# A change to a kernel

A Trainium2 kernel in raw Bass. Each change is traced through the code before it is run; then its result is given, and at the end why.

## The inputs

From the reference program:

~~~python
D_MODEL = 1024
BATCH = 1
SEQ = 2048
DEPTH = 1
CHUNK = 64
N_MIXERS = 4
HEAD_DIM = 64
N_HEADS = D_MODEL // HEAD_DIM
MIX_WIDTH = N_HEADS * HEAD_DIM
A_KV_HEADS = 2
A_WINDOW = 128
A_WINDOW_CHUNKS = A_WINDOW // CHUNK
B_QBLOCK = 128
C_KERNEL = 31
C_CHANNELS = MIX_WIDTH
D_PREV_CHUNKS = 8
D_BAND = D_PREV_CHUNKS + 1
D_MAX_REL = 128
D_REL_SIZE = (CHUNK - 1) + D_MAX_REL + 1
N_MEM = 256
MEM_HEADS = 4
MEM_WIDTH = MEM_HEADS * HEAD_DIM
BRANCH_WIDTH = MIX_WIDTH + MEM_WIDTH
EPS = 1e-6
NEG = -1e30
A_IN = N_HEADS * HEAD_DIM + 2 * A_KV_HEADS * HEAD_DIM
B_IN = 3 * MIX_WIDTH + N_HEADS
C_IN = 2 * C_CHANNELS
D_IN = 3 * MIX_WIDTH
MIXER_IN = (A_IN, B_IN, C_IN, D_IN)
kernel_name = 'hybrid_streaming_encoder_block'
_drawn_inputs = setup_inputs
def setup_inputs(seed: int = 0) -> dict:
    key = jax.random.key(seed)
    ks = jax.random.split(key, 26)
    f32 = jnp.float32
    def nrm(k, shape, scale):
        return jax.random.normal(k, shape, f32) * scale
    def gain(k, shape):
        return 1.0 + 0.1 * jax.random.normal(k, shape, f32)
    nA, nB, nC, nD = (len(range(m, DEPTH, N_MIXERS)) for m in range(N_MIXERS))
    def cols(m):
        return MIXER_IN[m] + MEM_WIDTH + BRANCH_WIDTH
    return {
        'x': nrm(ks[0], (BATCH, SEQ, D_MODEL), 1.0),
        'mem': nrm(ks[1], (BATCH, N_MEM, D_MODEL), 1.0),
        'norm_g': gain(ks[2], (DEPTH, D_MODEL)),
        'mem_q_norm_g': gain(ks[3], (DEPTH, HEAD_DIM)),
        'w_out': nrm(ks[4], (DEPTH, BRANCH_WIDTH, D_MODEL), BRANCH_WIDTH ** -0.5),
        'a_w_in': nrm(ks[5], (nA, D_MODEL, cols(0)), D_MODEL ** -0.5),
        'a_q_norm_g': gain(ks[6], (nA, HEAD_DIM)),
        'a_k_norm_g': gain(ks[7], (nA, HEAD_DIM)),
        'a_sink': nrm(ks[8], (nA, N_HEADS), 0.5),
        'b_w_in': nrm(ks[9], (nB, D_MODEL, cols(1)), D_MODEL ** -0.5),
        'b_f_bias': 1.0 + 0.5 * jax.random.normal(ks[10], (nB, N_HEADS), f32),
        'b_q_norm_g': gain(ks[11], (nB, HEAD_DIM)),
        'b_k_norm_g': gain(ks[12], (nB, HEAD_DIM)),
        'c_w_in': nrm(ks[13], (nC, D_MODEL, cols(2)), D_MODEL ** -0.5),
        'c_pw_bias': nrm(ks[14], (nC, 2 * C_CHANNELS), 0.02),
        'c_dw_w': nrm(ks[15], (nC, C_KERNEL, C_CHANNELS), C_KERNEL ** -0.5),
        'c_dw_bias': nrm(ks[16], (nC, C_CHANNELS), 0.02),
        'c_ln_g': gain(ks[17], (nC, C_CHANNELS)),
        'c_ln_b': nrm(ks[18], (nC, C_CHANNELS), 0.02),
        'd_w_in': nrm(ks[19], (nD, D_MODEL, cols(3)), D_MODEL ** -0.5),
        'd_q_norm_g': gain(ks[20], (nD, HEAD_DIM)),
        'd_k_norm_g': gain(ks[21], (nD, HEAD_DIM)),
        'd_rel_bias': nrm(ks[22], (nD, N_HEADS, D_REL_SIZE), 0.5),
        'mem_norm_g': gain(ks[23], (D_MODEL,)),
        'mem_w_kv': nrm(ks[24], (D_MODEL, 2 * MEM_WIDTH), D_MODEL ** -0.5),
        'mem_k_norm_g': gain(ks[25], (HEAD_DIM,)),
    }
def setup_inputs(seed=0):
    import zlib
    import numpy as np
    out = dict(_drawn_inputs(seed))
    spreads = {}
    factors = {'mem_q_norm_g': 8.0,
     'a_q_norm_g': 4.417,
     'a_k_norm_g': 4.775,
     'a_sink': 64.0,
     'mem_norm_g': 8.0,
     'mem_k_norm_g': 8.0}
    for name, (base, spread) in spreads.items():
        noise = np.random.default_rng([zlib.crc32(name.encode()), seed]).standard_normal(out[name].shape)
        drawn = base * np.exp(spread * noise) if base else spread * noise
        out[name] = __import__('jax').numpy.asarray(drawn.astype(out[name].dtype))
    for name, factor in factors.items():
        out[name] = (out[name] * factor).astype(out[name].dtype)
    return out
~~~

## The kernel

This version passes the check below. Parts that the changes do not touch are left out, as marked.

~~~python
from contextlib import ExitStack
import concourse.bass as bass
from concourse import mybir
F32 = mybir.dt.float32
F32R = mybir.dt.float32r
BF16 = mybir.dt.bfloat16
ALU = mybir.AluOpType
ACT = mybir.ActivationFunctionType
AX = mybir.AxisListType
P = 128
D_MODEL, SEQ, N_MEM = 1024, 2048, 256
HD = 64
CHUNK = 64
N_HEADS, KV_HEADS, MEM_HEADS = 16, 2, 4
EPS = 1e-6
BLOCK = 512
BLOCKS = SEQ // BLOCK
TILES = BLOCK // P
KT = D_MODEL // P
YT = (N_HEADS + MEM_HEADS) // 2
PAIRS = N_HEADS // 2
CPB = BLOCK // CHUNK
BIG = 3.0e38
A_KV, A_Q0, A_Q1 = 0, 8, 16
G_0, G_1, G_2 = 24, 28, 36
O_0, O_1 = 44, 54
STEPS = 64
LEAD = 3
WRING = 4
YRING = 3
UNITS = STEPS // 2
A_ENDS = (7, 15, 23)
G_ENDS = {27: (0, 2), 35: (2, 4), 43: (6, 4)}
O_ENDS = {53: 0, 63: 1}
FINALS = (*A_ENDS, *G_ENDS, *O_ENDS)
PRO_CHUNKS = KT
MEM_UNITS = 8
WIN_UNITS = 16
N_UNITS = MEM_UNITS + WIN_UNITS
T_LAG, PV_LAG = 2, 3
SLOTS = {}
for i in range(MEM_UNITS + PV_LAG):
    SLOTS[2 * 13 + 2 * i] = (0, MEM_UNITS, i)
for i in range(WIN_UNITS + PV_LAG):
    SLOTS[2 * 28 + round(i * 31 / (WIN_UNITS + PV_LAG - 1))] = (MEM_UNITS, WIN_UNITS, i)
def stage(half_step, lag):
    if half_step not in SLOTS:
        return []
    first, units, i = SLOTS[half_step]
    return [first + i - lag] if 0 <= i - lag < units else []
MEM_UNIT = ((0, 0), (1, 0), (1, 1), (0, 1), (2, 0), (3, 0), (3, 1), (2, 1))
PT_SLOT = [(0, 1, 2, 1)[u % 4] if u < MEM_UNITS else u % 2 for u in range(N_UNITS)]
PV_UNITS = [u for u in range(N_UNITS) if u >= MEM_UNITS or u % 2 == 1]
MEM_PVS = MEM_UNITS // 2
TP_AT = {(23, 1): ("r", 0, 0)}
# ... lines 56 to 58 left out
for hs in SLOTS:
    for u in stage(hs, T_LAG):
        TP_AT[(hs // 2, 2 * (hs % 2) + 1)] = ("p", u, 0)
TP_ORDER = sorted(TP_AT)
TP_INDEX = {key: i for i, key in enumerate(TP_ORDER)}
TP_OF = {TP_AT[key]: TP_INDEX[key] for key in TP_ORDER}
TP_HI = {}
for key in TP_ORDER:
    if TP_AT[key][0] == "p":
        TP_HI[key] = len(TP_HI)
PRO_TP = 2
X_SPLIT = {46 + 2 * k: k for k in range(KT)}
X_SQUARE = {2: 0, 3: 1, 4: 2, 5: 3}
Y_GATE = {38: 0, 39: 1, **{42 + k: k for k in range(2, YT)}}
def banks(n):
    return sum(2 if e == 27 else 4 for e in FINALS if e <= n)
def bank_free(n, t):
    return {A_KV: ("o_done", t - 3), A_Q0: ("u_raw", t + 1), A_Q1: ("u_raw", 4 + t + 1), G_0: ("u_raw", 8 + t + 1),
            G_1: ("g_raw", t + 1) if t < 2 else ("u_raw", 8 + t + 1), G_2: ("g_raw", 2 + t + 1),
            O_0: ("g_raw", 6 + t + 1), O_1: ("o_done", t + 1)}[n]
class Count:
    def __init__(self, sem, per, base):
        self.sem, self.per, self.base = sem, per, base
    def at(self, turn, n):
        return turn * self.per + (self.base + n)
def encoder_layer(nc, x, xT, mem, memT, w_in, w_gate0, w_out, w_kv, norm_gains, gains, sink, ident_d, alibi, out):
    ctx = ExitStack()
    with ctx:
        def sb(name, shape, dt=F32):
            return ctx.enter_context(nc.sbuf_tensor(name, shape, dt))
        def count(name, per, base):
            return Count(ctx.enter_context(nc.semaphore(name)), per, base)
        raw = sb("raw", [P, 2, 1024])
        ws = sb("w_split", [P, WRING, 2, 512], F32R)
        xnT = sb("xnT", [P, 2, KT, BLOCK], F32R)
        xraw = sb("xraw", [P, 2, 512])
# ... lines 95 to 106 left out
        pT = sb("pT", [P, 3, 2, 512], F32R)
        y = sb("y", [P, YT, BLOCK])
        gate = sb("gate", [P, YT, BLOCK])
        ys = sb("y_split", [P, YRING, 2, BLOCK], F32R)
        res = sb("res", [P, TILES, 512])
        bias = sb("alibi_sb", [P, 3, PAIRS, P])
# ... lines 113 to 123 left out
        uss = sb("uss", [P, TILES, 8])
        uvar = sb("uvar", [P, TILES, 8])
        ur = sb("ur", [P, TILES, 8])
        nmax = sb("nmax", [P, 3, 4])
        dsk = sb("dsk", [P, 3, 4])
        esk = sb("esk", [P, 3, 4])
        den = sb("den", [P, 3, 4])
        dtot = sb("dtot", [P, 3, 4])
        rinv = sb("rinv", [P, 3, 4])
        acc = [ctx.enter_context(nc.psum_tensor(f"acc{i}", [P, 512], F32)) for i in range(TILES)]
        tp = [ctx.enter_context(nc.psum_tensor(f"tp{i}", [P, 512], F32)) for i in range(2)]
        sc = ctx.enter_context(nc.psum_tensor("sc", [P, 512], F32))
        yb = ctx.enter_context(nc.psum_tensor("yb", [P, 512], F32))
        raw_full = [count(f"raw_full{i}", 16 * UNITS // 2, 16) for i in range(2)]
        w_hi = count("w_hi", STEPS, PRO_CHUNKS)
        w_lo = count("w_lo", STEPS, PRO_CHUNKS)
        step_done = count("step_done", STEPS - len(FINALS), PRO_CHUNKS - 2)
        acc_done = count("acc_done", 30, 4)
        nat_full = [count(f"nat_full{i}", 16, 16) for i in range(TILES)]
        xraw_full = [count(f"xraw_full{i}", 64, 0) for i in range(2)]
        xT_full = [count(f"xT_full{i}", 0, 16) for i in range(4)]
        memT_full = [count(f"memT_full{i}", 0, 16) for i in range(4)]
        mem_full = [count(f"mem_full{i}", 0, 16) for i in range(2)]
        kv_full = [count(f"kv_full{i}", 0, 16) for i in range(2)]
        x_hi = count("x_hi", KT, 2 * KT)
        x_lo = count("x_lo", KT, 2 * KT)
        x_sq = count("x_sq", 4, 2)
        x_var = count("x_var", 4, 2)
        x_r = count("x_r", 4, 2)
        r_diag = count("r_diag", 1, 0)
        u_raw = count("u_raw", 12, 2)
# ... lines 155 to 162 left out
        halo = count("halo", 1, 1)
        tp_full = count("tp_full", len(TP_ORDER), PRO_TP)
        tp_hi = count("tp_hi", len(TP_HI), 0)
        tp_free = count("tp_free", len(TP_ORDER), PRO_TP)
        sc_full = count("sc_full", N_UNITS, 0)
        sc_neg = count("sc_neg", N_UNITS, 0)
# ... lines 169 to 172 left out
        p_norm = count("p_norm", N_UNITS, 0)
        y_full = count("y_full", len(PV_UNITS), 0)
        y_half = count("y_half", len(PV_UNITS), 0)
        y_free = count("y_free", len(PV_UNITS), 0)
        g_raw = count("g_raw", YT, 0)
        g_th = count("g_th", YT, 0)
        g_done = count("g_done", YT, 0)
        y_prod = count("y_prod", YT, 0)
        y_hi = count("y_hi", 2 * YT, 0)
        y_lo = count("y_lo", 2 * YT, 0)
        res_full = count("res_full", 32, 0)
        o_done = count("o_done", 8, 4)
        stored = count("stored", 128, 64)
        gx_full = count("gx_full", 0, 16)
        bias_full = count("bias_full", 0, 48)
        const = count("const", 0, 48)
        ready = count("ready", 0, 0)
        def step_over(b, n):
            if n in FINALS or n == -1:
                return acc_done, acc_done.at(b, banks(n))
            return step_done, step_done.at(b, sum(m not in FINALS for m in range(n + 1)))
        block = ctx.enter_context(nc.Block())
        def w_unit(u):
            if u < 12:
                return w_in[u // 4, :, (u % 4) * 1024:(u % 4 + 1) * 1024]
            if u < 14:
                return w_gate0[:, (u - 12) * 1024:(u - 11) * 1024]
            if u < 22:
                return w_in[3 + (u - 14) // 4, :, ((u - 14) % 4) * 1024:((u - 14) % 4 + 1) * 1024]
            return w_out[(u - 22) // 5, :, ((u - 22) % 5) * 1024:((u - 22) % 5 + 1) * 1024]
        def x_tok(t):
            return y[:, 2 * t:2 * t + 2, :].rearrange("p a b -> p (a b)")
        def mem_tok(t):
            return (u_tok[:, 2:4, :], y[:, 8:10, :])[t].rearrange("p a b -> p (a b)")
        def mem_feat(k):
            return (xraw[:, k // 2, :] if k < 4 else gate[:, 6 + k // 2, :])[:, (k % 2) * 256:(k % 2 + 1) * 256]
        def kv_unit(u):
            return raw[:, u, :] if u < 2 else res[:, 2 * (u - 2):2 * (u - 1), :].rearrange("p a b -> p (a b)")
        def kv_chunk(c):
            return kv_unit(c // 2)[:, (c % 2) * 512:(c % 2 + 1) * 512]
        def kv_landed(c):
            return raw_full[c // 2] if c < 4 else kv_full[c // 2 - 2]
        y_lows = xraw[:, 0, :]
        def heads(ap):
            return ap.rearrange("p (h d) -> p h d", d=HD)
        def raw_chunk(c):
            return raw[:, (c // 2) % 2, (c % 2) * 512:(c % 2 + 1) * 512]
        @block.sync
        def _(sp):
            def load(dst, src, signal):
                sp.dma_start(dst, src).then_inc(signal.sem, 16)
            for i in range(2):
                load(xraw[:, i, :], memT[:, i * 512:(i + 1) * 512], memT_full[i])
# ... lines 226 to 231 left out
                load(kv_unit(2 + i), w_kv[:, (2 + i) * 1024:(3 + i) * 1024], kv_full[i])
            for dst, src in ((ident[:], ident_d), (gn[:], gains), (snk[:], sink)):
                load(dst, src, const)
            for i in range(4):
                load(gate[:, 2 * i:2 * i + 2, :].rearrange("p a b -> p (a b)"),
                     xT[0, :, i * 1024:(i + 1) * 1024], xT_full[i])
                if i < 2:
                    sp.wait_ge(w_lo.sem, 2 * i + 2)
                    load(raw[:, i, :], w_unit(i), raw_full[i])
            for t in range(TILES):
                load(x_tok(t), x[t * P:(t + 1) * P, :], nat_full[t])
            for i in range(3):
                load(bias[:, i], alibi[:, i], bias_full)
            with sp.Fori(0, BLOCKS) as b:
                for u in range(UNITS):
                    sp.wait_ge(w_lo.sem, w_lo.at(b, 2 * u + 2))
                    sp.dma_start(raw[:, u % 2, :], w_unit((u + 2) % UNITS)).then_inc(raw_full[u % 2].sem, 16)
                    if u >= 22 and (u - 22) < KT:
                        k = u - 22
                        sp.wait_ge(x_lo.sem, x_lo.at(b, k - 1))
                        if k == 0:
                            sp.wait_ge(y_free.sem, y_free.at(b, len(PV_UNITS)))
                        sp.dma_start(xraw[:, k % 2, :], xT[bass.ds(b + 1, 1), :, k * 512:(k + 1) * 512].rearrange(
                            "a p n -> (a p) n")).then_inc(xraw_full[k % 2].sem, 16)
                    if u in (23, 30):
                        o = (23, 30).index(u)
                        sp.wait_ge(stored.sem, stored.at(b, 64 * o))
                        sp.dma_start(res[:], x[bass.ds(b * BLOCK, BLOCK), o * 512:(o + 1) * 512].rearrange(
                            "(t p) n -> p t n", p=P)).then_inc(res_full.sem, 16)
                    if u == UNITS - 1:
                        sp.wait_ge(y_lo.sem, y_lo.at(b, 2 * YT))
                        for t in range(TILES):
                            sp.dma_start(x_tok(t), x[bass.ds(b * BLOCK + (BLOCK + t * P), P), :]).then_inc(
                                nat_full[t].sem, 16)
                    if u in (28, 31):
                        o = (28, 31).index(u)
                        for t in range(TILES):
                            sp.wait_ge(o_done.sem, o_done.at(b, 4 * o + t + 1))
                            sp.dma_start(out[bass.ds(b * BLOCK + t * P, P), o * 512:(o + 1) * 512],
                                         res[:, t, :]).then_inc(stored.sem, 16)
            sp.wait_ge(stored.sem, stored.at(BLOCKS, 0))
            for i in range(2):
                sp.wait_ge(raw_full[i].sem, raw_full[i].at(BLOCKS, 16))
            for t in range(TILES):
                sp.wait_ge(nat_full[t].sem, nat_full[t].at(BLOCKS, 0))
        @block.gpsimd
        def _(pool):
            pool.memset(zeros[:], 0.0).then_inc(ready.sem, 1)
            pool.memset(half[:], -0.5).then_inc(ready.sem, 1)
            pool.memset(kTe[:, 0, 1, :], 0.0).then_inc(ready.sem, 1)
            pool.memset(ones[:], 1.0).then_inc(ready.sem, 1)
            pool.sem_inc(stored.sem, 64)
            pool.sem_inc(o_done.sem, 4)
            def power(out_, in_):
                return pool.tensor_tensor(out_, in_, half[:, 0:in_.shape[1]], ALU.pow)
            def x_power(col, val):
                pool.wait_ge(x_var.sem, val)
                power(xr[:, col:col + 1], xvar[:, col:col + 1]).then_inc(x_r.sem, 1)
            pool.wait_ge(ready.sem, 4)
            x_power(4, 1)
            x_power(5, 2)
            for t in range(2):
                pool.wait_ge(u_var.sem, t + 1)
                power(ur[:, t, 0:4], uvar[:, t, 0:4]).then_inc(u_r.sem, 1)
            with pool.Fori(0, BLOCKS) as b:
                for n in range(STEPS):
                    for u in stage(2 * n, 1) + stage(2 * n + 1, 1):
                        pool.wait_ge(p_rinv.sem, p_rinv.at(b, u + 1))
                        segs = 2 if u < MEM_UNITS else 4
                        pv = ps[:, u % 3, :].rearrange("p (s k) -> p s k", s=segs)
                        pool.tensor_tensor(pv, pv, rinv[:, u % 3, 0:segs].unsqueeze(2).to_broadcast(
                            [P, segs, 512 // segs]), ALU.mult).then_inc(p_norm.sem, 1)
                    for s, e in enumerate(A_ENDS):
                        if n in (e + 1, e + 2):
                            for t in (2 * (n - e - 1), 2 * (n - e - 1) + 1):
                                pool.wait_ge(u_var.sem, u_var.at(b, 4 * s + t + 1))
                                power(ur[:, t, :], uvar[:, t, :]).then_inc(u_r.sem, 1)
                    if n in X_SQUARE:
                        k = X_SQUARE[n]
                        x_power(k, x_var.at(b, k + 1))
                    if n in Y_GATE:
                        k = Y_GATE[n]
                        pool.wait_ge(y_free.sem, y_free.at(b, MEM_PVS if k < 2 else len(PV_UNITS)))
                        pool.wait_ge(g_done.sem, g_done.at(b, k + 1))
                        pool.tensor_tensor(y[:, k, :], y[:, k, :], gate[:, k, :], ALU.mult).then_inc(y_prod.sem, 1)
        @block.scalar
        def _(act):
            def hi_of_chunk(c, src, landed, how_many, over):
                act.wait_ge(landed.sem, how_many)
                if over is not None:
                    act.wait_ge(over[0].sem, over[1])
                act.activation(ws[:, c % WRING, 0, :], src, ACT.Copy).then_inc(w_hi.sem, 1)
            def x_square(col, src, landed, how_many, before):
                act.wait_ge(landed.sem, how_many)
                if before is not None:
                    act.wait_ge(x_sq.sem, before)
                act.activation(tmp[:].rearrange("p a b -> p (a b)"), src, ACT.Square, scale=D_MODEL ** -0.5,
                               accum_out=xss[:, col:col + 1]).then_inc(x_sq.sem, 1)
            def x_hi_part(k, cols, src, g, wait, value):
                act.wait_ge(wait.sem, value)
                return act.activation(xnT[:, 0, k, cols], src, ACT.Copy, scale=gx[:, g, k:k + 1])
            def kv_hi(c):
                over = None if c < 4 else (acc_done, 2) if c == 7 else (step_done, c - 3)
                hi_of_chunk(c, kv_chunk(c), kv_landed(c), 16, over)
# ... lines 336 to 345 left out
            for t in range(2):
                act.wait_ge(acc_done.sem, t + 1)
                act.activation(u_tok[:, t, 0:256], acc[t][:, 0:256], ACT.Copy, scale=xr[:, 4 + t:5 + t]).then_inc(u_raw.sem, 1)
                act.wait_ge(u_raw.sem, t + 1)
                act.activation(tmp[:, t, 0:256], u_tok[:, t, 0:256], ACT.Square, scale=HD ** -0.5).then_inc(u_sq.sem, 1)
            kv_hi(6)
            kv_hi(7)
            for k in range(KT):
                if k % 2 == 0:
                    over = (acc_done, 4) if k == 6 else (step_done, 4 + k // 2)
                    act.wait_ge(over[0].sem, over[1])
                x_hi_part(k, slice(0, 512), gate[:, k, :], 0, xT_full[k // 2], 16).then_inc(x_hi.sem, 1)
                if k < LEAD:
                    hi_of_chunk(k, raw_chunk(k), raw_full[k // 2], 32, (step_done, k + 4))
                if k == 0:
                    for t in range(2):
                        act.wait_ge(acc_done.sem, 3 + t)
                        act.activation(mv[:, t, :, 0:HD], heads(acc[2 + t][:, 0:256]), ACT.Copy,
                                       scale=xr[:, 4 + t:5 + t]).then_inc(v_hi.sem, 1)
            def exponentials(b, u):
                r = u % 3
                segs = 2 if u < MEM_UNITS else 4
                w = 512 // segs
                act.wait_ge(sc_neg.sem, sc_neg.at(b, u + 1))
                for s in range(segs):
                    last = act.activation(ps[:, r, s * w:(s + 1) * w], ps[:, r, s * w:(s + 1) * w], ACT.Exp,
                                          bias=nmax[:, r, s:s + 1], scale=-1.0, accum_out=den[:, r, s:s + 1])
                if u >= MEM_UNITS:
                    act.wait_ge(sk_arg.sem, sk_arg.at(b, u - MEM_UNITS + 1))
                    last = act.activation(esk[:, r, :], dsk[:, r, :], ACT.Exp)
                last.then_inc(p_exp.sem, 1)
            def y_low(b, u):
                act.wait_ge(y_full.sem, y_full.at(b, PV_UNITS.index(u) + 1))
                if u < MEM_UNITS:
                    for hp in range(2):
                        last = act.activation(y_lows[64 * hp:64 * hp + 64, 0:256],
                                              yb[64:128, hp * 256:(hp + 1) * 256], ACT.Copy)
                else:
                    g = (u - MEM_UNITS) % 2
                    last = act.activation(y_lows[64 * g:64 * g + 64, :], yb[64:128, :], ACT.Copy)
                last.then_inc(y_half.sem, 1)
            with act.Fori(0, BLOCKS) as b:
                for n in range(STEPS):
                    c = n + LEAD
                    landed = raw_full[(c // 2) % 2]
                    hi_of_chunk(c, raw_chunk(c), landed, landed.at(b, 16 * (c // 4 + 1)), step_over(b, c - WRING))
                    if O_0 - 2 <= n < STEPS - 2:
                        i = n + 2 - O_0
                        over = step_over(b, n - 1)
                        act.wait_ge(y_prod.sem, y_prod.at(b, min(i, YT - 1) + 1))
                        act.wait_ge(over[0].sem, over[1])
                        act.activation(ys[:, i % YRING, 0, :], y[:, i % YT, :], ACT.Copy).then_inc(y_hi.sem, 1)
                    if n in X_SQUARE:
                        k = X_SQUARE[n]
                        if k == 0:
                            act.wait_ge(u_ss.sem, u_ss.at(b, 0))
                        x_square(k, x_tok(k), nat_full[k], nat_full[k].at(b, 0), x_sq.at(b, k))
                    if n in X_SPLIT:
                        k = X_SPLIT[n]
                        x_hi_part(k, slice(0, 512), xraw[:, k % 2, :], 0, xraw_full[k % 2],
                                  xraw_full[k % 2].at(b, 16 * (k // 2 + 1))).then_inc(x_hi.sem, 1)
                    for half_ in range(2):
                        key = (n, 2 * half_ + 1)
                        if key in TP_HI:
                            i = TP_AT[key][1]
                            act.wait_ge(tp_full.sem, tp_full.at(b, TP_INDEX[key] + 1))
                            act.activation(pT[:, PT_SLOT[i], 0, :], tp[TP_INDEX[key] % 2][:], ACT.Copy).then_inc(tp_hi.sem, 1)
                        for u in stage(2 * n + half_, 0):
                            exponentials(b, u)
                        for u in stage(2 * n + half_, PV_LAG):
                            if u in PV_UNITS:
                                y_low(b, u)
                        if n - 1 in G_ENDS and 2 * half_ < G_ENDS[n - 1][1]:
                            k0 = G_ENDS[n - 1][0]
                            for t in (2 * half_, 2 * half_ + 1):
                                act.wait_ge(g_raw.sem, g_raw.at(b, k0 + t + 1))
                                act.activation(u_tok[:, t, :] if k0 else tmp[:, t, :], gate[:, k0 + t, :],
                                               ACT.Tanh).then_inc(g_th.sem, 1)
                        if n in A_ENDS:
                            s = A_ENDS.index(n)
                            if (s, half_) == (0, 0):
                                act.wait_ge(x_r.sem, x_r.at(b, TILES))
                            for t in (2 * half_, 2 * half_ + 1):
                                act.wait_ge(acc_done.sem, acc_done.at(b, 4 * s + t + 1))
                                act.activation(u_tok[:, t, :], acc[t][:], ACT.Copy,
                                               scale=xr[:, t:t + 1]).then_inc(u_raw.sem, 1)
                    for s, e in enumerate(A_ENDS):
                        if n in (e + 1, e + 2):
                            for t in (2 * (n - e - 1), 2 * (n - e - 1) + 1):
                                if s == 0:
                                    act.activation(vO[:, t, :, 0:HD], heads(u_tok[:, t, P:2 * P]), ACT.Copy).then_inc(v_hi.sem, 1)
                                act.wait_ge(u_ss.sem, u_ss.at(b, 4 * s + t - 1))
                                act.activation(tmp[:, t % 2, :], u_tok[:, t, :], ACT.Square,
                                               scale=HD ** -0.5).then_inc(u_sq.sem, 1)
                    if n in A_ENDS:
                        act.wait_ge(u_raw.sem, u_raw.at(b, 4 * A_ENDS.index(n) + 4))
        @block.vector
        def _(dve):
            def lo_of_chunk(c, src, val):
                dve.wait_ge(w_hi.sem, val)
                dve.tensor_tensor(ws[:, c % WRING, 1, :], src, ws[:, c % WRING, 0, :].bitcast(F32),
                                  ALU.subtract).then_inc(w_lo.sem, 1)
            def x_mean(col, val):
                dve.wait_ge(x_sq.sem, val)
                dve.tensor_scalar(xvar[:, col:col + 1], xss[:, col:col + 1], EPS, None, ALU.add).then_inc(x_var.sem, 1)
            def x_lo_part(k, cols, src, g, val):
                dve.wait_ge(x_hi.sem, val)
                dve.scalar_tensor_tensor(out=xnT[:, 1, k, cols], in0=src, scalar=gx[:, g, k:k + 1],
                                         in1=xnT[:, 0, k, cols].bitcast(F32), op0=ALU.mult,
                                         op1=ALU.subtract).then_inc(x_lo.sem, 1)
            def head_squares(t, heads, sq_val, ss_val):
                dve.wait_ge(u_sq.sem, sq_val)
                dve.tensor_reduce(uss[:, t, 0:heads], tmp[:, t % 2, 0:heads * HD].rearrange("p (h d) -> p h d", d=HD),
                                  AX.X, ALU.add).then_inc(u_ss.sem, 1)
                dve.wait_ge(u_ss.sem, ss_val)
                dve.tensor_scalar(uvar[:, t, 0:heads], uss[:, t, 0:heads], EPS, None, ALU.add).then_inc(u_var.sem, 1)
            def scale_heads(t, h0, h1):
                v = u_tok[:, t, h0 * HD:h1 * HD].rearrange("p (h d) -> p h d", d=HD)
                return dve.tensor_tensor(v, v, ur[:, t, h0:h1].unsqueeze(2).to_broadcast([P, h1 - h0, HD]), ALU.mult)
            def kv_lo(c):
                lo_of_chunk(c, kv_chunk(c), c + 1)
# ... lines 467 to 487 left out
            for k in range(KT):
# ... lines 489 to 491 left out
                if k == 0:
                    for t in range(2):
                        dve.wait_ge(v_hi.sem, t + 1)
                        dve.scalar_tensor_tensor(out=mv[:, t, :, HD:], in0=heads(acc[2 + t][:, 0:256]),
                                                 scalar=xr[:, 4 + t:5 + t], in1=mv[:, t, :, 0:HD].bitcast(F32), op0=ALU.mult,
                                                 op1=ALU.subtract).then_inc(v_lo.sem, 1)
                if k == 1:
                    for t in range(2):
# ... lines 500 to 503 left out
            def scores(b, u):
                r = u % 3
                if u < MEM_UNITS:
                    for s in range(2):
                        last = dve.tensor_tensor_reduce(
                            ps[:, r, s * 256:(s + 1) * 256], sc[:, s * 256:(s + 1) * 256], zeros[:], -1.0, BIG,
                            ALU.add, ALU.min, nmax[:, r, s:s + 1])
                    last.then_inc(sc_neg.sem, 1)
                    return
                c, g = (u - MEM_UNITS) // 2, (u - MEM_UNITS) % 2
                table = 2 if c == 0 else c % 2
                for s in range(4):
                    pair = 4 * g + s
                    last = dve.tensor_tensor_reduce(
                        ps[:, r, s * P:(s + 1) * P], sc[:, s * P:(s + 1) * P], bias[:, table, pair, :], -1.0,
                        nsnk[:, pair:pair + 1], ALU.add, ALU.min, nmax[:, r, s:s + 1])
                last.then_inc(sc_neg.sem, 1)
                dve.wait_ge(sc_neg.sem, sc_neg.at(b, u + 1))
                dve.tensor_tensor(dsk[:, r, :], nmax[:, r, :], nsnk[:, 4 * g:4 * g + 4],
                                  ALU.subtract).then_inc(sk_arg.sem, 1)
            def denominators(b, u):
                r = u % 3
                segs = 2 if u < MEM_UNITS else 4
                dve.wait_ge(p_exp.sem, p_exp.at(b, u + 1))
                if u >= MEM_UNITS:
                    dve.tensor_tensor(dtot[:, r, :], den[:, r, :], esk[:, r, :], ALU.add).then_inc(d_sum.sem, 1)
                    dve.wait_ge(d_sum.sem, d_sum.at(b, u - MEM_UNITS + 1))
                total = den if u < MEM_UNITS else dtot
                dve.reciprocal(rinv[:, r, 0:segs], total[:, r, 0:segs]).then_inc(p_rinv.sem, 1)
            def tp_event(b, n, place):
                key = (n, place)
                if key not in TP_INDEX:
                    return
                kind, s, t = TP_AT[key]
                bank = tp[TP_INDEX[key] % 2]
                if kind == "p":
                    dve.wait_ge(tp_hi.sem, tp_hi.at(b, TP_HI[key] + 1))
                    dve.tensor_tensor(pT[:, PT_SLOT[s], 1, :], bank[:], pT[:, PT_SLOT[s], 0, :].bitcast(F32),
                                      ALU.subtract).then_inc(tp_free.sem, 1)
                    return
                dve.wait_ge(tp_full.sem, tp_full.at(b, TP_INDEX[key] + 1))
                if kind == "r":
                    dve.tensor_scalar(rbc[:], bank[:], 0.5, None, ALU.mult).then_inc(tp_free.sem, 1)
                elif s == 0:
                    dve.tensor_scalar(kTo[:, t, :], bank[:, 0:P], gn[:, 2:3], None, ALU.mult)
                    dve.tensor_scalar(kTe[:, t, 0, :], bank[:, 0:CHUNK], gn[:, 2:3], None, ALU.mult)
                    if t == TILES - 1:
                        dve.wait_ge(halo.sem, halo.at(b, 0))
                    dve.tensor_scalar(kTe[:, t + 1, 1, :], bank[:, CHUNK:P], gn[:, 2:3], None, ALU.mult)
                    dve.tensor_scalar(mqT[:, :, t * P:(t + 1) * P], bank[:, P:3 * P].rearrange("p (k t) -> p k t", k=2),
                                      gn[:, 1:2], None, ALU.mult).then_inc(tp_free.sem, 1)
                else:
                    j0 = 4 * (s - 1)
                    for cc in range(2):
                        last = dve.tensor_scalar(qT[:, 2 * t + cc, j0:j0 + 4, :],
                                                 bank[:].rearrange("p (j c q) -> p j c q", c=2, q=CHUNK)[:, :, cc, :],
                                                 gn[:, 0:1], None, ALU.mult)
                    last.then_inc(tp_free.sem, 1)
            def y_out(b, u):
                dve.wait_ge(y_half.sem, y_half.at(b, PV_UNITS.index(u) + 1))
                if u < MEM_UNITS:
                    t, a = min(MEM_UNIT[u - 1], MEM_UNIT[u])
                    for hp in range(2):
                        h = slice(64 * hp, 64 * hp + 64)
                        last = dve.tensor_tensor(y[h, a, t * P:(t + 2) * P], yb[0:64, hp * 256:(hp + 1) * 256],
                                                 y_lows[h, 0:256], ALU.add)
                else:
                    c, g = (u - MEM_UNITS) // 2, (u - MEM_UNITS) % 2
                    h = slice(64 * g, 64 * g + 64)
                    last = dve.tensor_tensor(y[h, 2:10, c * CHUNK:(c + 1) * CHUNK],
                                             yb[0:64, :].rearrange("p (j q) -> p j q", q=CHUNK),
                                             y_lows[h, :].rearrange("p (j q) -> p j q", q=CHUNK), ALU.add)
                last.then_inc(y_free.sem, 1)
            def attention(b, n, half_):
                hs = 2 * n + half_
                for u in stage(hs, 0):
                    if u == MEM_UNITS:
                        dve.wait_ge(bias_full.sem, 48)
                    dve.wait_ge(sc_full.sem, sc_full.at(b, u + 1))
                for u in stage(hs, 1):
                    denominators(b, u)
                early = bool(stage(hs, 0) and stage(hs, 1))
                if early:
                    scores(b, stage(hs, 0)[0])
                if half_ == 0:
                    lo_of_chunk(n + LEAD, raw_chunk(n + LEAD), w_hi.at(b, n + LEAD + 1))
                tp_event(b, n, 2 * half_)
                for u in stage(hs - 1, PV_LAG):
                    if u in PV_UNITS:
                        y_out(b, u)
                for u in stage(hs, 0):
                    if not early:
                        scores(b, u)
                accumulator(b, n, 2 * half_)
                tp_event(b, n, 2 * half_ + 1)
                accumulator(b, n, 2 * half_ + 1)
            def accumulator(b, n, t):
                if n in G_ENDS and t < G_ENDS[n][1]:
                    k = G_ENDS[n][0] + t
                    dve.wait_ge(acc_done.sem, acc_done.at(b, 12 + k + 1))
                    dve.tensor_tensor(gate[:, k, :], acc[t][:], rbc[:], ALU.mult).then_inc(g_raw.sem, 1)
                if n in O_ENDS:
                    o = O_ENDS[n]
                    if t == 0:
                        dve.wait_ge(res_full.sem, res_full.at(b, 16 * (o + 1)))
                    dve.wait_ge(acc_done.sem, acc_done.at(b, 22 + 4 * o + t + 1))
                    dve.tensor_tensor(res[:, t, :], acc[t][:], res[:, t, :], ALU.add).then_inc(o_done.sem, 1)
            def silu(b, n, half_):
                if n - 2 in G_ENDS and 2 * half_ < G_ENDS[n - 2][1]:
                    k0 = G_ENDS[n - 2][0]
                    for t in (2 * half_, 2 * half_ + 1):
                        dve.wait_ge(g_th.sem, g_th.at(b, k0 + t + 1))
                        dve.scalar_tensor_tensor(out=gate[:, k0 + t, :], in0=u_tok[:, t, :] if k0 else tmp[:, t, :],
                                                 scalar=1.0, in1=gate[:, k0 + t, :], op0=ALU.add,
                                                 op1=ALU.mult).then_inc(g_done.sem, 1)
            with dve.Fori(0, BLOCKS) as b:
                for n in range(STEPS):
                    if n == 22:
                        dve.wait_ge(x_r.sem, x_r.at(b, 0))
# ... lines 623 to 628 left out
                    for s, e in enumerate(A_ENDS):
                        if n in (e + 1, e + 2):
                            for t in (2 * (n - e - 1), 2 * (n - e - 1) + 1):
                                head_squares(t, 8, u_sq.at(b, 4 * s + t + 1), u_ss.at(b, 4 * s + t + 1))
                                if s == 0:
                                    dve.wait_ge(v_hi.sem, v_hi.at(b, t + 1))
                                    dve.tensor_tensor(vO[:, t, :, HD:], heads(u_tok[:, t, P:2 * P]),
                                                  vO[:, t, :, 0:HD].bitcast(F32), ALU.subtract).then_inc(v_lo.sem, 1)
                        if n in (e + 2, e + 3):
                            for t in (2 * (n - e - 2), 2 * (n - e - 2) + 1):
# ... lines 639 to 659 left out
                    if O_0 - 2 <= n < STEPS - 2:
                        i = n + 2 - O_0
                        dve.wait_ge(y_hi.sem, y_hi.at(b, i + 1))
                        dve.tensor_tensor(ys[:, i % YRING, 1, :], y[:, i % YT, :], ys[:, i % YRING, 0, :].bitcast(F32),
                                          ALU.subtract).then_inc(y_lo.sem, 1)
                    if n == 48:
                        dve.wait_ge(y_full.sem, y_full.at(b, len(PV_UNITS)))
                        dve.tensor_copy(bias[:, 2], bias[:, 0])
                        dve.tensor_copy(vE[64:128, 0], vE[64:128, TILES].bitcast(F32))
                        dve.tensor_copy(kTe[:, 0, 1, :], kTe[:, TILES, 1, :]).then_inc(halo.sem, 1)
        @block.tensor
        def _(pe):
            PASSES = ((0, 0), (0, 1), (1, 0))
            for c in range(PRO_CHUNKS):
                pe.wait_ge(w_lo.sem, c + 1)
                if c < 4:
                    pe.wait_ge(x_lo.sem, 2 * c + 2)
# ... lines 677 to 719 left out
            def p_transposes(b, u, bank):
                pe.wait_ge(p_norm.sem, p_norm.at(b, u + 1))
                for j in range(4):
                    i = (j % 2) * 2 + j // 2 if u < MEM_UNITS else j
                    last = pe.transpose(bank[:, j * P:(j + 1) * P], ps[:, u % 3, i * P:(i + 1) * P], ident[:])
                return last
            def pv(b, u):
# ... lines 727 to 747 left out
                last.then_inc(y_full.sem, 1)
            def tp_event(b, n, place):
                key = (n, place)
                if key not in TP_INDEX:
                    return
                kind, i, h = TP_AT[key]
                index = TP_INDEX[key]
                bank = tp[index % 2]
                pe.wait_ge(tp_free.sem, tp_free.at(b, max(index - 1, 0)))
                if kind == "r":
                    pe.wait_ge(r_diag.sem, r_diag.at(b, 1))
                    pe.matmul(bank[:], ones[:], tmp[:, 0, :], start=True, stop=True).then_inc(tp_full.sem, 1)
                    return
                if kind == "p":
                    p_transposes(b, i, bank).then_inc(tp_full.sem, 1)
                    return
                s, t = i, h
                pe.wait_ge(u_n.sem, u_n.at(b, 4 * s + t + 1))
                cols = (0, 2, 3) if s == 0 else (0, 1, 2, 3)
                for j, cblk in enumerate(cols):
                    last = pe.transpose(bank[:, j * P:(j + 1) * P], u_tok[:, t, cblk * P:(cblk + 1) * P], ident[:])
                last.then_inc(tp_full.sem, 1)
            def group(b, n, t):
                ring = n % WRING
                if n < G_0:
                    k, K = n % 8, KT
                    return [(xnT[:, a, k, t * P:(t + 1) * P], ws[:, ring, w, :]) for a, w in PASSES], k == 0, k == K - 1
                if n < G_1:
                    m = n - G_0
                    return [(ws[:, ring, w, kk * 256 + t * P:kk * 256 + (t + 1) * P], xnT[:, a, 2 * m + kk, :])
                            for kk in range(2) for w, a in PASSES], m == 0, m == 3
                if n < O_0:
                    k = (n - G_1) % 8
                    return [(ws[:, ring, w, t * P:(t + 1) * P], xnT[:, a, k, :]) for w, a in PASSES], k == 0, k == 7
                k = (n - O_0) % YT
                yr = (n - O_0) % YRING
                return [(ys[:, yr, a, t * P:(t + 1) * P], ws[:, ring, w, :]) for a, w in PASSES], k == 0, k == YT - 1
            with pe.Fori(0, BLOCKS) as b:
                for n in range(STEPS):
                    pe.wait_ge(w_lo.sem, w_lo.at(b, n + 1))
                    if n >= O_0:
                        pe.wait_ge(y_lo.sem, y_lo.at(b, n - O_0 + 1))
                    if n < KT:
                        pe.wait_ge(x_lo.sem, x_lo.at(b, n + 1 - KT))
                    tiles = 2 if G_0 <= n < G_1 else 4
                    for t in range(4):
                        if t % 2 == 0:
                            for u in stage(2 * n + t // 2, 0):
                                qk(b, u)
                        tp_event(b, n, t)
                        if t % 2 == 1:
                            for u in stage(2 * n + t // 2, PV_LAG):
                                if u in PV_UNITS:
                                    pv(b, u)
                        if t >= tiles:
                            continue
                        ops, first, final = group(b, n, t)
                        if first:
                            who, how_many = bank_free(n, t)
                            cnt = {"o_done": o_done, "u_raw": u_raw, "g_raw": g_raw}[who]
                            pe.wait_ge(cnt.sem, cnt.at(b, how_many))
                        for i, (lhs, rhs) in enumerate(ops):
                            last = pe.matmul(acc[t][:], lhs, rhs, start=(first and i == 0),
                                             stop=(final and i == len(ops) - 1))
                        if final:
                            last.then_inc(acc_done.sem, 1)
                    if not final:
                        last.then_inc(step_done.sem, 1)
def head_columns():
    import numpy as np
    d = np.arange(HD)
    mem_cols = [N_HEADS * HD + h * HD + d for h in (0, 2, 1, 3)]
    win_cols = [h * HD + d for j in range(PAIRS) for h in (j, PAIRS + j)]
    return np.concatenate(mem_cols), np.concatenate(win_cols)
# ... lines 822 to 838 left out
def kernel(**inputs):
# ... lines 840 to 853 left out
    def chunks(w):
        k, n = w.shape
        return w.reshape(k // P, P, n).transpose(1, 0, 2).reshape(P, -1)
# ... lines 857 to 860 left out
    arrays = {
# ... lines 862 to 871 left out
        "gains": np.stack([np.tile(np.asarray(g), 2) for g in gains], axis=1),
# ... lines 873 to 878 left out
    for name, a in arrays.items():
        a = np.ascontiguousarray(a)
        feeds[f"in_{name}"] = a
        args.append(nc.dram_tensor(f"in_{name}", a.shape, F32, kind="ExternalInput").ap())
    args.append(nc.dram_tensor("out_0", (SEQ, D_MODEL), F32, kind="ExternalOutput").ap())
# ... lines 884 to 887 left out
~~~

## The check

Each version is built for the chip and then run in the instruction-level simulator with its race detector on. The run must end, and the outputs must be finite and agree with the reference within bounds. A version can fail by a data race, a semaphore race, a deadlock, NaN or inf, wrong values, a read of memory that it has not written, or a refusal by the build. The simulator fills memory that was never written with NaN and refuses most reads of bytes that still belong to an earlier tile.

## Change 1, to the kernel above

~~~diff
--- before.py
+++ after.py
@@ -76,6 +76,7 @@
     return {A_KV: ("o_done", t - 3), A_Q0: ("u_raw", t + 1), A_Q1: ("u_raw", 4 + t + 1), G_0: ("u_raw", 8 + t + 1),
             G_1: ("g_raw", t + 1) if t < 2 else ("u_raw", 8 + t + 1), G_2: ("g_raw", 2 + t + 1),
             O_0: ("g_raw", 6 + t + 1), O_1: ("o_done", t + 1)}[n]
+POOL_LO = range(32, 48)
 class Count:
     def __init__(self, sem, per, base):
         self.sem, self.per, self.base = sem, per, base
@@ -136,7 +137,8 @@
         yb = ctx.enter_context(nc.psum_tensor("yb", [P, 512], F32))
         raw_full = [count(f"raw_full{i}", 16 * UNITS // 2, 16) for i in range(2)]
         w_hi = count("w_hi", STEPS, PRO_CHUNKS)
-        w_lo = count("w_lo", STEPS, PRO_CHUNKS)
+        w_lo = count("w_lo", STEPS - len(POOL_LO), PRO_CHUNKS)
+        w_lo_pool = count("w_lo_pool", len(POOL_LO), 0)
         step_done = count("step_done", STEPS - len(FINALS), PRO_CHUNKS - 2)
         acc_done = count("acc_done", 30, 4)
         nat_full = [count(f"nat_full{i}", 16, 16) for i in range(TILES)]
@@ -191,6 +193,10 @@
             if n in FINALS or n == -1:
                 return acc_done, acc_done.at(b, banks(n))
             return step_done, step_done.at(b, sum(m not in FINALS for m in range(n + 1)))
+        def lo_done(b, c):
+            turns, c = divmod(c, STEPS)
+            who = w_lo_pool if c in POOL_LO else w_lo
+            return who, who.at(b, turns * who.per + sum((m in POOL_LO) == (c in POOL_LO) for m in range(c + 1)))
         block = ctx.enter_context(nc.Block())
         def w_unit(u):
             if u < 12:
@@ -244,7 +250,8 @@
                 load(bias[:, i], alibi[:, i], bias_full)
             with sp.Fori(0, BLOCKS) as b:
                 for u in range(UNITS):
-                    sp.wait_ge(w_lo.sem, w_lo.at(b, 2 * u + 2))
+                    split = lo_done(b, 2 * u + 1)
+                    sp.wait_ge(split[0].sem, split[1])
                     sp.dma_start(raw[:, u % 2, :], w_unit((u + 2) % UNITS)).then_inc(raw_full[u % 2].sem, 16)
                     if u >= 22 and (u - 22) < KT:
                         k = u - 22
@@ -295,6 +302,11 @@
                 power(ur[:, t, 0:4], uvar[:, t, 0:4]).then_inc(u_r.sem, 1)
             with pool.Fori(0, BLOCKS) as b:
                 for n in range(STEPS):
+                    if n + LEAD in POOL_LO:
+                        c = n + LEAD
+                        pool.wait_ge(w_hi.sem, w_hi.at(b, c + 1))
+                        pool.tensor_tensor(ws[:, c % WRING, 1, :], raw_chunk(c), ws[:, c % WRING, 0, :].bitcast(F32),
+                                           ALU.subtract).then_inc(w_lo_pool.sem, 1)
                     for u in stage(2 * n, 1) + stage(2 * n + 1, 1):
                         pool.wait_ge(p_rinv.sem, p_rinv.at(b, u + 1))
                         segs = 2 if u < MEM_UNITS else 4
@@ -405,6 +417,9 @@
                         x_hi_part(k, slice(0, 512), xraw[:, k % 2, :], 0, xraw_full[k % 2],
                                   xraw_full[k % 2].at(b, 16 * (k // 2 + 1))).then_inc(x_hi.sem, 1)
                     for half_ in range(2):
+                        for u in stage(2 * n + half_ - 1, PV_LAG):
+                            if u in PV_UNITS:
+                                y_low(b, u)
                         key = (n, 2 * half_ + 1)
                         if key in TP_HI:
                             i = TP_AT[key][1]
@@ -412,9 +427,6 @@
                             act.activation(pT[:, PT_SLOT[i], 0, :], tp[TP_INDEX[key] % 2][:], ACT.Copy).then_inc(tp_hi.sem, 1)
                         for u in stage(2 * n + half_, 0):
                             exponentials(b, u)
-                        for u in stage(2 * n + half_, PV_LAG):
-                            if u in PV_UNITS:
-                                y_low(b, u)
                         if n - 1 in G_ENDS and 2 * half_ < G_ENDS[n - 1][1]:
                             k0 = G_ENDS[n - 1][0]
                             for t in (2 * half_, 2 * half_ + 1):
@@ -585,12 +597,12 @@
                 early = bool(stage(hs, 0) and stage(hs, 1))
                 if early:
                     scores(b, stage(hs, 0)[0])
-                if half_ == 0:
-                    lo_of_chunk(n + LEAD, raw_chunk(n + LEAD), w_hi.at(b, n + LEAD + 1))
-                tp_event(b, n, 2 * half_)
                 for u in stage(hs - 1, PV_LAG):
                     if u in PV_UNITS:
                         y_out(b, u)
+                if half_ == 0 and n + LEAD not in POOL_LO:
+                    lo_of_chunk(n + LEAD, raw_chunk(n + LEAD), w_hi.at(b, n + LEAD + 1))
+                tp_event(b, n, 2 * half_)
                 for u in stage(hs, 0):
                     if not early:
                         scores(b, u)
@@ -784,7 +796,8 @@
                 return [(ys[:, yr, a, t * P:(t + 1) * P], ws[:, ring, w, :]) for a, w in PASSES], k == 0, k == YT - 1
             with pe.Fori(0, BLOCKS) as b:
                 for n in range(STEPS):
-                    pe.wait_ge(w_lo.sem, w_lo.at(b, n + 1))
+                    split = lo_done(b, n)
+                    pe.wait_ge(split[0].sem, split[1])
                     if n >= O_0:
                         pe.wait_ge(y_lo.sem, y_lo.at(b, n - O_0 + 1))
                     if n < KT:
~~~

### Trace

**Step 1. The diff, in order.**
1. `POOL_LO = range(32, 48)`: a new constant naming 16 weight chunks.
2. `w_lo` now has 48 per turn with base 8; the new semaphore `w_lo_pool` has 16 per turn with base 0.
3. `lo_done(b, c)`: picks the semaphore and value for chunk c.
4. SP: the wait before each load of `raw[:, u % 2, :]` uses `lo_done(b, 2 * u + 1)`.
5. Pool: at n = 29..44 it writes `ws[:, c % WRING, 1, :]` from `raw_chunk(c)` and the high part.
6. ACT: `y_low` moves from half step hs to hs + 1, ahead of the `pT` copies and `exponentials`; it reads `yb` and writes `y_lows` (`xraw[:, 0, :]`).
7. DVE: `y_out` moves ahead of `lo_of_chunk` and `tp_event`; `lo_of_chunk` is skipped for pool chunks.
8. PE: the chunk wait uses `lo_done(b, n)`.

**Step 2. Are the split counts consistent?** The prologue gives `w_lo` 8 from the kv chunks, then chunks 0, 1 and 2 count as the first three of turn 0. Part of the prologue is left out, but `base` is unchanged, and SP's printed prologue waits of 2 and 4 remain below it.

In the loop, DVE at n handles chunk n + 3. At n = 0 that is chunk 3, and `lo_done(0, 3)` gives 8 + 4 = 12. Chunk 31 gives 8 + 32 = 40. Chunk 48 is the next DVE chunk and gives 41. Chunk 63 gives 56 = 48 + 8. At n = 61..63 the chunks are 64, 65 and 66, which are outside `range(32, 48)`, so DVE does them as chunks 0..2 of turn 1; `lo_done(1, 0)` asks 48 + 8 + 1 = 57, the 57th increment. Pool: chunk 32 asks b·16 + 1 and chunk 47 asks b·16 + 16. The counts agree.

**Step 3. May `raw` be overwritten before both its chunks are split?** SP at u waits only for chunk 2u + 1. Chunks 32 and 47 bound the range at an even start and an odd end, so both chunks of a unit belong to one engine and one semaphore. At u = 16 SP waits `w_lo_pool` ≥ 2, so chunks 32 and 33 are both counted. Each Pool split waits for `w_hi.at(b, c + 1)`, which covers ACT's read. Closed by `split = lo_done(b, 2 * u + 1)`.

**Step 4. Is the Pool instruction legal and ordered?** Its operands are `raw` (F32), `ws` high bitcast to F32 and `ws` low (F32R), all in SBUF; the Trainium skill's PSUM page bars GpSimd from PSUM, which is not touched here. The ring slot: for c = 32, ACT's high write waits `step_over(b, 28)`, so PE has finished chunk 28 in slot 0, and Pool waits on that high write. The bytes were written as raw by DMA and as high by ACT first. PE reads the low part after `lo_done`. The Trainium skill's GPSIMD page warns that consecutive Pool instructions are no barrier between cores; the neighbouring instructions touch `ps` or `y`, not `ws`, so nothing depends on such a barrier.

**Step 5. Can Pool's new wait at n block something PE needs in step n − 1?** `w_hi` for chunk n + 3 needs PE through step n − 1. The transposes of PE in step n − 1 use `p_norm` from a slot at least one half step earlier, at most half step 2n − 2, which Pool serves in its iteration n − 1, before the new wait. No cycle there.

**Step 6. The moved `y_low`: which half steps?** Window slots are `2 * 28 + round(i * 31 / 18)` for i = 0..18. First window PV: i = 3 gives 56 + round(5.17) = 61, unit 8, so `y_low` now runs at half step 62 (n = 31, half 0). Last: i = 18 gives 56 + 31 = 87, unit 8 + 18 − 3 = 23. `stage(2 * n + half_ - 1, PV_LAG)` equals `stage(87, 3)` at 2n + half_ = 88, that is n = 44, half 0. Formerly `y_low` of unit 23 ran at n = 43, half 1.

A middle case: at n = 31 ACT runs `hi_of_chunk(34)`, needing PE step 30, which contains the PV at half step 61. Then `y_low` meets `y_full`, and DVE's `y_out` at half step 62 meets `y_half`. PE's pv and these two stages stay in step.

**Step 7. Does anything on ACT's queue ahead of `y_low` at n = 44 depend on it?** ACT's iteration 44 issues `hi_of_chunk(47, ...)`, then this block, because 42 ≤ 44 < 62:
`act.wait_ge(y_prod.sem, y_prod.at(b, min(i, YT - 1) + 1))`, with i = 44 + 2 − 44 = 2. YT is (16 + 4) // 2 = 10, so the value is 3 in turn 0. Only afterwards does the `half_` loop reach `y_low` of unit 23.

Who supplies the third `y_prod`? `Y_GATE` is {38: 0, 39: 1, 44: 2, ..., 51: 9}, all ten of the turn's increments, on Pool. Columns 0 and 1 give 2. Column k = 2 at Pool's n = 44 first waits `y_free.at(b, ... len(PV_UNITS))`; `PV_UNITS` has 4 memory and 16 window units, so the value is 20.

`y_free` is incremented once per `y_out`. The 20th is `y_out(b, 23)`, which DVE issues at half step 88 and which begins with `dve.wait_ge(y_half.sem, y_half.at(b, 20))`. The 20th `y_half` comes from `last.then_inc(y_half.sem, 1)` in `y_low(b, 23)`.

The cycle: ACT waits for `y_prod` 3, Pool waits for `y_free` 20, DVE waits for `y_half` 20, and that lies behind ACT's own wait.

**Step 8. Could left-out lines break the cycle?** The left-out DVE lines 639 to 659 might hold other work, but `y_prod` has a per-turn total of YT = 10, which Pool's ten increments already fill, and `y_free` and `y_half` have totals of 20, filled by `y_out` and `y_low`. An extra increment would break every later turn's values. The Trainium skill's PSUM page calls ScalarE's queue strict FIFO, so ACT cannot run `y_low` ahead of the wait. The cycle is in turn 0 and does not depend on timing.

In the earlier order `y_low(b, 23)` stood in iteration 43, before the i = 2 wait, so that order had no such cycle.

**Step 9. Remaining places.** At i = 0 and 1 (n = 42, 43) ACT asks for `y_prod` 1 and 2; Pool's columns 0 and 1 need only 4 memory PVs and `g_done` 1 and 2, which are set at n = 29 in `silu`, so ACT passes those. Memory PVs at half steps 34, 38, 42 and 46 move to 35, 39, 43 and 47, before any `y_prod` wait. Within a turn, the next `y_low` reuses `y_lows` only after pv, whose wait on `y_free` is among the left-out lines; the move leaves the order `y_low`, `y_out` per unit intact.

**Step 10. Weighing.** The chunk split to Pool holds in counts, ring and `raw` reuse. The delayed `y_low` puts the last PV's copy behind a wait that needs its result. Every schedule reaches it in turn 0 at step 44, and no earlier fault was found. The forecast is a deadlock between ACT, Pool and DVE.

Verdict before the run: it deadlocks (chance of passing: 3 in 100).

### Result

The version deadlocked.

~~~text
DeadlockException: Deadlock detected!
simulate(): machine quiescent with 31 timeline(s) still parked — deadlock:
  core 0 I-1631: parked on SemWait { wait: SyncWait { sync_type: semaphore, id: 157, ant_name: Some("y_prod"), wait_mode: sem_ge_reg, wait_value: None, wait_reg: Some("Activation_tmp_1432") }, receive_overhead_ns: 4 }
  core 0 I-2768: parked on SemWait { wait: SyncWait { sync_type: semaphore, id: 152, ant_name: Some("y_half"), wait_mode: sem_ge_reg, wait_value: None, wait_reg: Some("DVE_tmp_2765") }, receive_overhead_ns: 7 }
  core 0 I-4540: parked on SemWait { wait: SyncWait { sync_type: semaphore, id: 159, ant_name: Some("y_lo"), wait_mode: sem_ge_reg, wait_value: None, wait_reg: Some("PE_tmp_3735") }, receive_overhead_ns: 29 }
[cut]
~~~

## Why change 1 failed

Another version passed the same check. Against the failing version:

~~~diff
--- before.py
+++ after.py
@@ -401,12 +401,6 @@
                     c = n + LEAD
                     landed = raw_full[(c // 2) % 2]
                     hi_of_chunk(c, raw_chunk(c), landed, landed.at(b, 16 * (c // 4 + 1)), step_over(b, c - WRING))
-                    if O_0 - 2 <= n < STEPS - 2:
-                        i = n + 2 - O_0
-                        over = step_over(b, n - 1)
-                        act.wait_ge(y_prod.sem, y_prod.at(b, min(i, YT - 1) + 1))
-                        act.wait_ge(over[0].sem, over[1])
-                        act.activation(ys[:, i % YRING, 0, :], y[:, i % YT, :], ACT.Copy).then_inc(y_hi.sem, 1)
                     if n in X_SQUARE:
                         k = X_SQUARE[n]
                         if k == 0:
@@ -441,6 +435,12 @@
                                 act.wait_ge(acc_done.sem, acc_done.at(b, 4 * s + t + 1))
                                 act.activation(u_tok[:, t, :], acc[t][:], ACT.Copy,
                                                scale=xr[:, t:t + 1]).then_inc(u_raw.sem, 1)
+                    if O_0 - 2 <= n < STEPS - 2:
+                        i = n + 2 - O_0
+                        over = step_over(b, n - 1)
+                        act.wait_ge(y_prod.sem, y_prod.at(b, min(i, YT - 1) + 1))
+                        act.wait_ge(over[0].sem, over[1])
+                        act.activation(ys[:, i % YRING, 0, :], y[:, i % YT, :], ACT.Copy).then_inc(y_hi.sem, 1)
                     for s, e in enumerate(A_ENDS):
                         if n in (e + 1, e + 2):
                             for t in (2 * (n - e - 1), 2 * (n - e - 1) + 1):
~~~

The message parks one instruction on `y_prod`, one on `y_half` and one on `y_lo`; the Pool line is cut.

At n = 44 ACT reaches the `ys` block first, with i = 44 + 2 − `O_0` where `O_0` is 44, so i = 2, and waits `y_prod` 3. Only column k = 2 (`42 + k` = 44 in `Y_GATE`) supplies it, and Pool first waits `y_free` 20, likely its park. The 20th `y_free` is `y_out(b, 23)`, on DVE at half step 88, waiting `y_half` 20. That increment is `y_low(b, 23)`, moved by `stage(2 * n + half_ - 1, PV_LAG)` from half step 87 to 88, behind ACT's own wait. PE's park on `y_lo` follows: step 46 likely wants the third `y_lo`.

The repair places the `if O_0 - 2 <= n < STEPS - 2:` block after the `half_` loop, so `y_low(b, 23)` issues before the `y_prod` 3 wait. It cures the cycle: every wait keeps its value.

The rule comes from the code's waits, with a skill page: the PSUM page calls the ScalarE and VectorE queues strict FIFO. By that, a chip would hang too; not run.

The trace in hindsight. The forecast was right. Step 7 decided it: ACT's wait for `y_prod` 3 stands ahead of `y_low(b, 23)`, whose `y_half` DVE needs before Pool can pass `y_free` 20. The parks on `y_prod` and `y_half` match that step. The park on `y_lo` agrees with it, since PE needs the third `y_lo` at step 46.

One sentence of step 4 is false: it says that the neighbouring Pool instructions touch `ps` or `y`, not `ws`. At n = 43 Pool issues only the split of chunk 46, so the split of chunk 47 at n = 44 follows it directly, and both write `ws`. They use ring slots 2 and 3 and neither reads what the other wrote, so the step's conclusion stands.

Step 9 leans on left-out lines for pv's wait on `y_free`. Step 2 leaves part of the prologue count unseen. The passing version keeps the weight split on Pool and the later `y_low`, so its pass speaks for the counts of steps 2 and 3 in the simulator. Step 8's doubt about unseen DVE lines is settled by the reported parks.

To carry over. When a change moves a producer later on an in-order queue, list every wait it now stands behind and follow each back through the other engines to see whether it needs that producer, checking the last unit of the turn.
